# A change to a kernel

A Trainium2 kernel in raw Bass. Each change is traced through the code before it is run; then its result is given, and at the end why.

## The inputs

From the reference program:

~~~python
D_MODEL = 1024
BATCH = 1
SEQ = 1024
DEPTH = 1
DEC_BATCH = 8
DEC_SEQ = 16
PAST_LEN = 512
CHUNK = 64
Q_BLOCK = 128
EPS = 1e-6
M_HEAD_DIM = 64
M_INNER = D_MODEL
M_HEADS = M_INNER // M_HEAD_DIM
M_GROUPS = 4
M_HPG = M_HEADS // M_GROUPS
M_STATE = 128
CONV_W = 4
CONV_DIM = M_INNER + 2 * M_GROUPS * M_STATE
SB_HEAD_DIM = 64
SB_HEADS = D_MODEL // SB_HEAD_DIM
SB_WIDTH = SB_HEADS * SB_HEAD_DIM
SB_SCALE = SB_HEAD_DIM ** -0.5
D_FF = -(-8 * D_MODEL // (3 * 256)) * 256
PLE_DIM = 256
OFF_Z = 0
OFF_XBC = OFF_Z + M_INNER
OFF_DT = OFF_XBC + CONV_DIM
OFF_Q = OFF_DT + M_HEADS
OFF_K = OFF_Q + SB_WIDTH
OFF_V = OFF_K + SB_WIDTH
OFF_GA = OFF_V + SB_WIDTH
OFF_GB = OFF_GA + D_MODEL
IN_COLS = OFF_GB + D_MODEL
kernel_name = "ssd_stickbreaking_gated_hybrid_step"
~~~

The reference program's inputs, by name, type and shape:

~~~text
x_prompt: float32 [1, 1024, 1024]
x_sample: float32 [8, 16, 1024]
cache_k: float32 [1, 8, 16, 512, 64]
cache_v: float32 [1, 8, 16, 512, 64]
state_conv: float32 [1, 8, 3, 2048]
state_ssm: float32 [1, 8, 16, 64, 128]
p_prompt: float32 [1, 1, 1024, 256]
p_sample: float32 [1, 8, 16, 256]
norm_mix_g: float32 [1, 1024]
w_in: float32 [1, 1024, 8208]
conv_w: float32 [1, 4, 2048]
conv_b: float32 [1, 2048]
dt_bias: float32 [1, 16]
a_log: float32 [1, 16]
d_skip: float32 [1, 16]
mnorm_g: float32 [1, 1024]
w_a: float32 [1, 1024, 1024]
w_b: float32 [1, 1024, 1024]
w_out: float32 [1, 1024, 1024]
norm_ffn_g: float32 [1, 1024]
w_gate: float32 [1, 1024, 2816]
w_up: float32 [1, 1024, 2816]
w_down: float32 [1, 2816, 1024]
norm_ple_g: float32 [1, 1024]
w_ple_gate: float32 [1, 1024, 1024]
w_ple: float32 [1, 256, 1024]
final_norm_g: float32 [1024]
~~~

## The kernel

This version passes the check below. Parts that the changes do not touch are left out, as marked.

~~~python
import numpy as np
from contextlib import ExitStack
import concourse.bass as bass
from concourse import mybir
from concourse.alu_op_type import AluOpType as ALU
F32 = mybir.dt.float32
F32R = mybir.dt.float32r
BF16 = mybir.dt.bfloat16
ACT = mybir.ActivationFunctionType
ds = bass.ds
D, SEQ, NB, TD, PAST = 1024, 1024, 8, 16, 512
EPS = 1e-6
NEG = -1e30
P = 128
KT = D // P
ROWS = SEQ + NB * TD
RT = ROWS // P
RBN = 384
NRB = ROWS // RBN
PT = SEQ // P
HD, NH, NG, HPG, NS = 64, 16, 4, 4, 128
# ... lines 22 to 28 left out
OFF_Q = OFF_DT + NH
# ... lines 30 to 36 left out
START, DMA_HEAD = 1, 16
V_MIX, V_CW, V_CB, V_MN, V_FFN, V_PLE, V_ALL = 0, 8, 72, 88, 96, 104, 112
class Store:
    pass
class Steps:
    def __init__(self, sem):
        self.sem, self.base = sem, HEAD
    def body(self, i, per):
        self.i, self.per, self.pos = i, per, 0
    def mark(self, ins):
        ins.then_inc(self.sem, 1)
# ... lines 48 to 64 left out
class WeightStream:
    def __init__(self, S):
        self.S = S
    def load(self, sp, u0, per, i, src):
        S = self.S
# ... lines 70 to 73 left out
        S = self.S
# ... lines 75 to 77 left out
    def split_lo(self, dve, u0, per, i, last_block):
        S = self.S
        dve.wait_ge(S.hi_done, HEAD + u0 + 1 + i * per)
        dve.wait_ge(S.acc_done, last_block)
        dve.tensor_tensor(S.w_lo[u0 % 2][:, :], S.raw[u0 % 2][:, :], S.w_hi[u0 % 2][:, :].bitcast(F32),
                          ALU.subtract).then_inc(S.lo_done, 1)
def product_block(S, pe, slot, acc, rhs, rb, ready, free, kts=KT, more=None):
# ... lines 85 to 111 left out
def stage_prologue(nc, S, A, first_tiles):
    with ExitStack() as ctx:
        def sb(name, shape, dt=F32):
            return ctx.enter_context(nc.sbuf_tensor(name, shape, dt))
        sem = S.sem
# ... lines 117 to 132 left out
        with nc.Block() as block:
            @block.sync
            def _(sp):
                def rows_in(r):
                    src = A.x_prompt[0, r * P:(r + 1) * P, :] if r < PT else A.x_sample.rearrange("b t d -> (b t) d")
# ... lines 138 to 140 left out
                sp.dma_start(gain[:, :], A.norm_mix_g[0:1, :].to_broadcast([P, D])).then_inc(gain_in, 16)
# ... lines 142 to 150 left out
                for v, dst in ((A.dt_bias, S.dt_bias), (A.a_log, S.a_log), (A.d_skip, S.d_heads)):
                    sp.dma_start(dst[:, :], v[0:1, :].to_broadcast([P, NH])).then_inc(par_in, 16)
# ... lines 153 to 157 left out
            def _(pool):
                count = [0]
                def link(ins):
                    count[0] += 1
                    ins.then_inc(made, 1)
                    pool.wait_ge(made, count[0])
                def fill(t, v):
                    link(pool.memset(t, v))
                def sel(out, in_, op, fill_, base, pattern, cm):
                    link(pool.affine_select(out=out, in_=in_, compare_op=op, fill=fill_, base=base,
# ... lines 168 to 171 left out
                sel(S.tri[:, :], S.ones[:, :], ALU.is_ge, 0.0, 0, [[1, P]], -1)
# ... lines 173 to 176 left out
                link(pool.tensor_tensor(S.tri_s[:, :], S.tri[:, :], S.same_batch[:, :], ALU.mult))
                fill(S.tmp[:, :], 0.0)
                sel(S.tmp[:, :], S.tmp[:, :], ALU.is_gt, NEG, 0, [[-1, P]], 1)
                link(pool.tensor_copy(S.mask_p[:, :], S.tmp[:, :]))
                link(pool.tensor_copy(S.ident_b[:, :], S.ident[:, :]))
# ... lines 182 to 186 left out
                link(pool.tensor_tensor(mask_f[:, :], mask_f[:, :], mask_g[:, :], ALU.add))
                link(pool.tensor_scalar(mask_f[:, :], mask_f[:, :], 1.0, -NEG, ALU.subtract, ALU.mult))
                for j in range(2):
                    fill(S.mask_s[j][:, :], NEG)
                    link(pool.tensor_copy(S.mask_s[j][:, 64 * j:64 * j + 64], mask_f[:, :]))
# ... lines 192 to 228 left out
            def _(dve):
# ... lines 230 to 240 left out
                def low(r):
                    dve.wait_ge(hi_ev, r + 1)
                    cols = slice(r * P, (r + 1) * P)
                    dve.tensor_tensor(S.R0_lo[:, :, cols], pt[r % 3][:, :, :],
                                      S.R0_hi[:, :, cols].bitcast(F32), ALU.subtract).then_inc(lo_ev, 1)
# ... lines 246 to 276 left out
def double_units():
    out = []
    for t in range(PT):
# ... lines 280 to 293 left out
    _, t, s0, n, first, final = DU[d]
# ... lines 295 to 303 left out
O_BANKS = [("p", t) for t in range(5)] + [("s", 0)] + [("p", t) for t in range(5, PT)] + [("s", 1)]
# ... lines 305 to 353 left out
TP_PAIRS = len(KV) + NTP * (NH // 2 - 1) + len(TP[True])
# ... lines 355 to 362 left out
def stage_pairs(nc, S, A, b0, u0, tiles, next_tiles):
    N = NH // 2
    assert NTP % 2 == 0 and NO % 2 == 0 and NU % 4 == 0 and N % 2 == 0, (NTP, NO, NU)
    with ExitStack() as ctx:
        def sb(name, shape, dt=F32):
            return ctx.enter_context(nc.sbuf_tensor(name, shape, dt))
        sem = S.sem
# ... lines 370 to 417 left out
        with nc.Block() as block:
# ... lines 419 to 489 left out
            def _(pe):
# ... lines 491 to 568 left out
                def values(t, d):
# ... lines 570 to 586 left out
                    pe.matmul(o[:, 0:P], w0[:, 0, :], v_rows[t.par][:, PT, :], start=True, stop=False).then_inc(S.av_done, 1)
# ... lines 588 to 623 left out
            def _(act):
# ... lines 625 to 693 left out
                def sigmoids(t, u):
# ... lines 695 to 697 left out
                    act.activation(keep[u % 2][:, 0:n], zb[u % 2][:, 0:n], ACT.Sigmoid, scale=-SB_SCALE)\
# ... lines 699 to 701 left out
                    act.activation(wgt[u % 4][:, 0:n], zb[u % 2][:, 0:n], ACT.Sigmoid, scale=SB_SCALE)\
# ... lines 703 to 734 left out
            def _(dve):
                def low(buf, kind, rb, par, staged):
# ... lines 737 to 739 left out
                    dve.tensor_tensor(lo[:, cols], buf[:, :], hi[:, cols].bitcast(F32), ALU.subtract).then_inc(packed, 1)
# ... lines 741 to 753 left out
                def drain(t, ev):
# ... lines 755 to 768 left out
                    else:
                        if x == 0:
                            dve.wait_ge(o_stored, DMA_HEAD + 16 * t.i)
                        for h in range(2):
                            cols = slice(SEQ + 64 * x, SEQ + 64 * x + 64)
                            ins = dve.tensor_copy(
                                o_t[64 * h:64 * h + 64, cols].rearrange("p (b t) -> p b t", t=TD),
                                src[64 * h:64 * h + 64, 0:P].rearrange("p (b h t) -> p b h t", h=2, t=TD)[:, :, h, :])
                            if h == 1:
                                ins.then_inc(S.tp_drained, 1)
# ... lines 779 to 834 left out
def stage_steps(nc, S, A):
    with ExitStack() as ctx:
# ... lines 837 to 840 left out
        sem = S.sem
        dt_t = S.dt_t
        raw = sb("dt_raw", [P, RT, NH])
        mag = sb("dt_mag", [P, RT, NH])
        rate = sb("rate", [P, NH])
        tb, sums, ends, batch = bank("dt_rows"), bank("sums"), bank("ends"), bank("batch_ends")
        act_s, dve_s, pe_s = sem("dt_act"), sem("dt_dve"), sem("dt_pe")
        def over_tiles(v):
            return v.unsqueeze(1).to_broadcast([P, RT, NH])
        with nc.Block() as block:
            @block.tensor
            def _(pe):
# ... lines 853 to 856 left out
                n = PT * NH
                flat = S.dta[:, :, :].rearrange("p r h -> p (r h)")
                for out, m, m_s in ((sums, S.tri, S.tri_s), (ends, S.ones, S.same_batch)):
                    pe.matmul(out[:, 0:n], m[:, :], flat[:, 0:n], start=True, stop=True)
                    pe.matmul(out[:, n:n + NH], m_s[:, :], flat[:, n:n + NH], start=True, stop=True)
                for k in range(KT):
                    last = pe.matmul(batch[:, NB * k:NB * k + NB],
                                     dt_t[:, k * P:(k + 1) * P],
                                     S.same_batch[:, 0:P:TD], start=True, stop=True)
                last.then_inc(pe_s, 1)
            @block.scalar
            def _(act):
                act.activation(rate[:, :], S.a_log[:, :], ACT.Exp).then_inc(act_s, 1)
                act.wait_ge(dve_s, 2)
                act.activation(mag[:, :, :], mag[:, :, :], ACT.Exp, scale=-1.0).then_inc(act_s, 1)
                act.wait_ge(act_s, 2)
                act.activation(mag[:, :, :], mag[:, :, :], ACT.Ln, bias=1.0).then_inc(act_s, 1)
                act.wait_ge(pe_s, 2)
                act.activation(S.chunk_decay[:, :, :].rearrange("p r h -> p (r h)"), ends[:, 0:RT * NH], ACT.Exp)\
                   .then_inc(act_s, 1)
                act.activation(S.batch_decay[:, :, :].rearrange("p k b -> p (k b)"), batch[:, 0:KT * NB], ACT.Exp)\
                   .then_inc(act_s, 1)
                act.wait_ge(dve_s, 7)
                act.activation(S.dt_end[:, :, :], S.dt_end[:, :, :], ACT.Exp).then_inc(act_s, 1)
            @block.vector
            def _(dve):
                dve.wait_ge(pe_s, 1)
                dve.tensor_tensor(raw[:, :, :], tb[:, 0:32 * RT].rearrange("p (r c) -> p r c", c=32)[:, :, 0:NH],
                                  over_tiles(S.dt_bias[:, :]), ALU.add).then_inc(dve_s, 1)
                dve.wait_ge(dve_s, 1)
                dve.scalar_tensor_tensor(mag[:, :, :], raw[:, :, :], -1.0, raw[:, :, :], ALU.mult, ALU.max)\
                   .then_inc(dve_s, 1)
                dve.wait_ge(act_s, 3)
                dve.scalar_tensor_tensor(S.dt[:, :, :], raw[:, :, :], 0.0, mag[:, :, :], ALU.max, ALU.add)\
                   .then_inc(dve_s, 1)
                dve.wait_ge(dve_s, 3)
                dve.scalar_tensor_tensor(S.dta[:, :, :], S.dt[:, :, :], -1.0, over_tiles(rate[:, :]),
                                         ALU.mult, ALU.mult).then_inc(dve_s, 1)
                dve.wait_ge(dve_s, 4)
                dve.tensor_copy(dt_t[:, 0:D].rearrange("p (h d) -> p h d", h=NH),
# ... lines 897 to 902 stand in the diff
                                  S.dsum[:, :, :].rearrange("p r h -> p (r h)"), ALU.subtract).then_inc(dve_s, 1)
                dve.wait_ge(act_s, 6)
                dve.tensor_tensor(S.dt_end[:, :, :], S.dt_end[:, :, :], S.dt[:, :, :], ALU.mult).then_inc(dve_s, 1)
SSD_TP = ["hist", "tail", ("rows", 0)]
for _c in range(PT):
    SSD_TP += [("rows", _c + 1), ("h0", _c)]
SSD_TP.append("state")
SSD_ORDER = (2, 3, 0, 1)
SILU_AT = (6, 8, 10, 12)
NTP2 = len(SSD_TP)
PAD = 3
XW = PAD + SEQ
XP_COLS = XW + NB * (PAD + TD)
def stage_ssd(nc, S, A, b0, ba0, u0, t0, tiles, next_tiles):
    BPI, PER = 24, 8
    HC = HPG * HD
    with ExitStack() as ctx:
        def sb(name, shape, dt=F32):
            return ctx.enter_context(nc.sbuf_tensor(name, shape, dt))
        def bank(name):
            return ctx.enter_context(nc.psum_tensor(name, [P, 512], F32))
        sem = S.sem
        xp = S.stream
        sg = sb("sig", [P, ROWS])
        zt = sb("z_t", [P, 2, ROWS])
        gb = sb("gb_t", [P, 2, ROWS])
        var, root, newton, rs = [sb(f"y_{n}", [P, RT]) for n in ("var", "root", "newton", "rstd")]
        seg = [sb(f"seg{n}", [P, HPG, P]) for n in range(2)]
        grow = [sb(f"grow{n}", [P, 2, P]) for n in range(2)]
        dx = [sb(f"dx{n}", [P, HPG, HD]) for n in range(2)]
        dxe = [sb(f"dxe{n}", [P, HPG, HD]) for n in range(2)]
        b_rows = [sb(f"b_rows{n}", [P, NS]) for n in range(2)]
        cbm = sb("cb_masked", [P, P])
        off = sb("y_off", [P, 2, P])
        state = sb("state", [P, HPG, HD])
        state_out = sb("state_out", [P, 2, NS])
        h0 = sb("h0", [P, 2, NB, NS])
        h0_t = [sb(f"h0_t{n}", [P, 2 * P]) for n in range(NB)]
        b_blk = sb("b_blocks", [P, 2, NS])
        in_four, in_two = sb("batch_mod_four", [P, 4]), sb("batch_mod_two", [P, 2])
        hist = sb("hist", [P, 4, P])
        tail = sb("tail", [P, 4, PAD * (NB + 1)])
# ... lines 945 to 951 stand in the diff
        tp = [bank("stp0"), bank("stp1")]
        al, cbb, stb, yy = bank("decay_rows"), bank("cb"), bank("states"), bank("ys")
        hist_clear, hist_in, h0_in = sem("hist_clear"), sem("hist_in"), sem("h0_in")
        tail_st, state_st, h0_st, gb_st, y_st = sem("tail_st"), sem("state_st"), sem("h0_st"), sem("gb_st"), sem("y_st")
        front, yy_done, st_done, norm_done = sem("front_done"), sem("yy_done"), sem("st_done"), sem("norm_sum")
        e_done, sg_done, gb_done, sq_done, rt_done = sem("e_done"), sem("sg_done"), sem("gb_done"), sem("ysq_done"), sem("rt_done")
        seg_done, m_done, y_read, h_done, conv_done, silu_done = (
            sem("seg_done"), sem("m_done"), sem("y_read"), sem("h_done"), sem("conv_done"), sem("silu_done"))
        gate_mul, var_done, y_done, loaded, xl_done, st_read = (
            sem("gate_mul"), sem("var_done"), sem("y_done"), sem("g_loaded"), sem("xl_done"), sem("st_read"))
        silu_z, rec_done, spread_done = sem("silu_z"), sem("yrec_done"), sem("spread_done")
        sq_added = sem("ysq_added")
        S.y_stored = y_st
        def b_end(i, n):
            return HEAD + b0 + BPI * i + n + 1
        def a_end(i, n):
            return HEAD + ba0 + BPI * i + n + 1
        def tpv(i, ev):
            return HEAD + t0 + NTP2 * i + SSD_TP.index(ev) + 1
        def channels(i):
            return ((0, 2, i * HC), (2, 1, D + i * NS), (3, 1, D + NG * NS + i * NS))
        with nc.Block() as block:
            @block.sync
            def _(sp):
                for s in (gb_st, state_st, tail_st, y_st, h0_st):
                    sp.nop().then_inc(s, DMA_HEAD)
                def load_hist(i):
                    for t, n, c in channels(i):
                        sp.dma_start(hist[0:NB * PAD, t:t + n, :].rearrange("r t c -> r (t c)"),
                                     A.state_conv[0].rearrange("b s c -> (b s) c")[:, ds(c, n * P)]).then_inc(hist_in, 16)
                def load_h0(i):
                    sp.wait_ge(h0_st, DMA_HEAD + 32 * i)
                    for q in range(2):
                        sp.dma_start(h0[:, q, :, :], A.state_ssm[0, :, ds(4 * i + 2 * q, 2)]
                                     .rearrange("b h p n -> (h p) b n")).then_inc(h0_in, 16)
                def store_y(i):
                    sp.wait_ge(y_done, START + 2 * i + 2)
                    sp.dma_start(S.d_y[ds(2 * i, 2)].rearrange("k p n -> p k n"), y[:, 0:2, :]).then_inc(y_st, 16)
                def body(i, first, last):
                    def weight(j):
                        if j < 4:
                            src = tiles(i, j + 4)
                        else:
                            src = next_tiles[j - 4] if last else tiles(i + 1, j - 4)
                        S.W.load(sp, u0 + 4 + j, PER, i, src)
                    for j in range(2):
                        weight(j)
                    if not first:
                        store_y(i - 1)
                    for j in range(2, 4):
# ... lines 1002 to 1039 left out
            def _(pe):
# ... lines 1041 to 1051 left out
                def begin_front(i, c):
                    rows = slice(c * P, (c + 1) * P)
                    out = open_tp(i, ("rows", c))
                    if c == 0:
                        pe.wait_ge(silu_done, START + 4 * i + 4)
                        pe.wait_ge(loaded, i + 1)
# ... lines 1058 to 1062 left out
                    pe.wait_ge(seg_done, START + RT * i + c)
                    pe.wait_ge(e_done, START + RT * i + c)
                    for h in range(HPG):
                        pe.transpose(al[:, h * P:(h + 1) * P], dsg[:, c, h:h + 1].to_broadcast([P, P]), S.ident[:, :])
                    pe.matmul(cbb[:, 0:P], y[:, 2, rows], y[:, 3, rows], start=True, stop=True).then_inc(front, 1)
                def back(i, c):
                    rows = slice(c * P, (c + 1) * P)
                    pe.wait_ge(m_done, RT * i + c + 1)
                    pe.wait_ge(y_read, START + RT * i + c)
                    for h in range(HPG):
                        half = slice(64 * (h % 2), 64 * (h % 2) + 64)
                        pe.matmul(yy[half, (h // 2) * P:(h // 2 + 1) * P], dx[c % 2][:, h, :], seg[c % 2][:, h, :],
                                  start=True, stop=True)
                    if c < PT:
                        pe.wait_ge(h_done, PT * i + i + c + 1)
# ... lines 1078 to 1081 left out
                        last.then_inc(yy_done, 1)
# ... lines 1083 to 1092 left out
                    last.then_inc(yy_done, 1)
                    pe.wait_ge(h_done, PT * i + i + PT + 1)
# ... lines 1095 to 1100 left out
                    for q in range(2):
                        for r in range(4):
                            part = slice(32 * r, 32 * r + 32)
                            ins = pe.matmul((stb, cbb, al, yy)[r][:, 2 * q * NS:2 * (q + 1) * NS],
                                            dxe[c % 2][part, 2 * q:2 * q + 2, :].rearrange("p h d -> p (h d)"),
                                            b_blk[part, :, :].rearrange("p b n -> p (b n)"), start=True, stop=True)
                            if q == 1:
                                ins.then_inc(st_done, 1)
# ... lines 1109 to 1115 left out
                def norm_sums(i):
                    pe.wait_ge(sq_added, i + 1)
# ... lines 1118 to 1122 left out
                def spread(i):
                    pe.wait_ge(rec_done, 5 * i + 5)
                    for r in range(RT):
                        last = pe.transpose((al, cbb, stb)[r // 3][:, (r % 3) * P:(r % 3 + 1) * P],
                                            rs[:, r:r + 1].to_broadcast([P, P]), S.ident[:, :])
# ... lines 1128 to 1141 left out
                def rest(i):
# ... lines 1143 to 1150 left out
                    for c in range(RT):
                        product(i, 15 + c)
                        if c < PT:
# ... lines 1154 to 1164 left out
            def _(act):
                act.nop().then_inc(e_done, START)
                def split(i, j):
                    S.W.split_hi(act, u0 + j + 2, PER, i, b_end(i, 3 * j + 2))
                def copy_block(i, n):
# ... lines 1170 to 1172 left out
                    if q < 4:
# ... lines 1174 to 1178 left out
                        ins = act.activation(xp[:, q, PAD + rb * RBN:PAD + rb * RBN + m], src[:, 0:m], ACT.Copy)
                        if rb == 2:
                            ins = act.activation(
                                xp[:, q, XW:].rearrange("p (b s) -> p b s", b=NB)[:, :, PAD:],
                                src[:, m:].rearrange("p (b s) -> p b s", b=NB), ACT.Copy)
                    elif q < 6:
                        if n == 12:
                            act.wait_ge(norm_done, START + i)
                        ins = act.activation(zt[:, q - 4, rb * RBN:(rb + 1) * RBN], src, ACT.Copy)
                    else:
                        if n == 18:
                            act.wait_ge(gb_st, DMA_HEAD + 16 * i)
                        ins = act.activation(gb[:, q - 6, rb * RBN:(rb + 1) * RBN], src, ACT.Copy)
                    ins.then_inc(S.acc_read_a, 1)
                    if n % 3 == 2:
                        split(i, n // 3)
                def silu_sig(i, m):
                    act.wait_ge(conv_done, START + 4 * i + m + 1)
                    act.wait_ge(silu_done, START + 4 * i + m)
                    if m == 0:
                        act.wait_ge(silu_z, START + 2 * i)
                    act.activation(sg[:, :], y[:, SSD_ORDER[m], :], ACT.Sigmoid).then_inc(sg_done, 1)
                def z_sig(i, q):
                    act.wait_ge(silu_done, START + 4 * i + 4)
                    act.wait_ge(silu_z, START + 2 * i + q)
                    act.wait_ge(S.acc_read_a, a_end(i, 14 + 3 * q))
                    act.activation(sg[:, :], zt[:, q, :], ACT.Sigmoid).then_inc(sg_done, 1)
                def gb_sig(i, q):
                    act.wait_ge(S.acc_read_a, a_end(i, 20 + 3 * q))
                    act.activation(gb[:, q, :], gb[:, q, :], ACT.Sigmoid).then_inc(gb_done, 1)
                def squares(i, q):
                    act.wait_ge(gate_mul, START + 2 * i + q + 1)
                    act.activation(zt[:, q, :], y[:, q, :], ACT.Square).then_inc(sq_done, 1)
                def roots(i):
                    act.wait_ge(var_done, START + i + 1)
                    act.activation(root[:, :], var[:, :], ACT.Sqrt).then_inc(rt_done, 1)
# ... lines 1215 to 1226 stand in the diff
                        if n < 2 and not first:
                            squares(i - 1, n)
                        if n == 2 and not first:
                            roots(i - 1)
                        if n in SILU_AT:
                            silu_sig(i, SILU_AT.index(n))
                    exps(i, 0)
                    for c in range(RT):
                        copy_block(i, 15 + c)
                        if c + 1 < RT:
                            exps(i, c + 1)
                        if c in (3, 5):
                            z_sig(i, c // 2 - 1)
                        if c in (6, 8):
                            gb_sig(i, c // 2 - 3)
                body(0, True)
                with act.Fori(1, NG) as i:
                    body(i, False)
                squares(NG - 1, 0)
                squares(NG - 1, 1)
                roots(NG - 1)
            @block.vector
            def _(dve):
                for s in (conv_done, gate_mul, xl_done, y_read, y_done, seg_done, st_read, var_done):
                    dve.nop().then_inc(s, START)
                steps = S.dve_steps
                def link(ins):
                    pos = steps.mark(ins)
                    dve.wait_ge(steps.sem, steps.value(pos))
                def drain(i, ev):
                    dve.wait_ge(S.tp_done, tpv(i, ev))
                    return tp[SSD_TP.index(ev) % 2]
                def split(i, j):
                    S.W.split_lo(dve, u0 + j + 2, PER, i, b_end(i, 3 * j + 2))
                def group_vectors(i):
# ... lines 1262 to 1268 left out
                    dve.tensor_copy(heads[:, :, :, :], S.heads[:, :, :, ds(4 * i, 4)]).then_inc(loaded, 1)
                    dve.wait_ge(loaded, i + 1)
                def conv(i, m):
                    q = SSD_ORDER[m]
                    dve.wait_ge(S.acc_read_a, a_end(i, 3 * m + 2))
                    if q == 0:
                        dve.wait_ge(y_st, DMA_HEAD + 16 * i)
                    p_in = xp[:, q, :]
                    s_in = xp[:, q, XW:].rearrange("p (b s) -> p b s", b=NB)
                    p_out = y[:, q, 0:SEQ]
                    s_out = y[:, q, SEQ:].rearrange("p (b s) -> p b s", b=NB)
                    for t in range(4):
                        for out, src in ((p_out, p_in[:, t:t + SEQ]), (s_out, s_in[:, :, t:t + TD])):
                            w = cw[:, t, q:q + 1]
                            if t == 0:
                                ins = dve.tensor_scalar(out, src, w, cw[:, 4, q:q + 1], ALU.mult, ALU.add)
                            else:
                                dve.wait_ge(steps.sem, steps.value(steps.pos - 1))
                                ins = dve.scalar_tensor_tensor(out, src, w, out, ALU.mult, ALU.add)
                            if t == 3 and out is s_out:
                                ins.then_inc(conv_done, 1)
                            else:
                                steps.mark(ins)
                def tails(i):
                    dve.tensor_copy(tail[:, :, 0:PAD], xp[:, :, XW - PAD:XW])
                    src = xp[:, :, XW:].rearrange("p q (b s) -> p q b s", b=NB)[:, :, :, TD:]
                    dve.tensor_copy(tail[:, :, PAD:].rearrange("p q (b s) -> p q b s", b=NB), src).then_inc(xl_done, 1)
                    n = PAD * (NB + 1)
                    src = drain(i, "tail")
                    dve.wait_ge(tail_st, DMA_HEAD + 96 * i)
                    dve.tensor_copy(tail_t[:, :, :].rearrange("r q c -> r (q c)"), src[0:n, :]).then_inc(S.tp_drained, 1)
                def rows(i, c):
                    src = drain(i, ("rows", c))
                    dve.wait_ge(st_done, START + 12 * i + max(c - 1, 0))
                    x = src[:, 0:HC].rearrange("p (h d) -> p h d", h=HPG)
                    for dst, s in ((dx, dtg), (dxe, deg)):
                        dve.tensor_tensor(dst[c % 2][:, :, :], x,
                                          s[:, c, :].unsqueeze(2).to_broadcast([P, HPG, HD]), ALU.mult)
                    dve.tensor_copy(b_rows[c % 2][:, :], src[:, HC:HC + NS]).then_inc(S.tp_drained, 1)
                def decays(i, c):
# ... lines 1309 to 1326 stand in the diff
                    for q in range(2):
                        dve.scalar_tensor_tensor(y[:, q, rows_], y[:, q, rows_], dg[:, q:q + 1],
                                                 yy[:, q * P:(q + 1) * P], ALU.mult, ALU.add)
                    link(dve.tensor_tensor(off[:, :, :], yy[:, 2 * P:4 * P].rearrange("p (q n) -> p q n", q=2),
                                           grow[c % 2][:, :, :], ALU.mult))
                    dve.tensor_tensor(y[:, 0:2, rows_], y[:, 0:2, rows_], off[:, :, :], ALU.add).then_inc(y_read, 1)
                    dve.wait_ge(y_read, START + RT * i + c + 1)
                def advance(i, c):
                    link(dve.tensor_tensor(state[:, :, :], state[:, :, :],
                                           cdg[:, c, :].unsqueeze(2).to_broadcast([P, HPG, HD]), ALU.mult))
                    dve.wait_ge(st_done, START + 12 * i + c + 1)
                    dve.tensor_tensor(state[:, :, :], state[:, :, :],
                                      stb[:, 0:HC].rearrange("p (h d) -> p h d", h=HPG), ALU.add).then_inc(h_done, 1)
                def keep_h0(i, b):
                    src = drain(i, ("h0", b))
                    if b == 0:
                        dve.wait_ge(y_read, START + RT * i)
                    dve.tensor_copy(h0_t[b][:, :], src[:, 0:2 * P]).then_inc(S.tp_drained, 1)
                def norm_factors(i):
                    dve.wait_ge(norm_done, START + i + 1)
                    dve.tensor_scalar(var[:, :], yy[:, 0:RT], 1.0 / HC, EPS, ALU.mult, ALU.add).then_inc(var_done, 1)
                    dve.wait_ge(rt_done, i + 1)
                    inverse_root(dve, var[:, :], root[:, :], newton[:, :], rs[:, :], rec_done, 5 * i)
                def norm(i):
                    dve.wait_ge(spread_done, i + 1)
                    for rb in range(NRB):
                        cols = slice(rb * RBN, (rb + 1) * RBN)
                        for q in range(2):
                            ins = dve.scalar_tensor_tensor(y[:, q, cols], y[:, q, cols], mn[:, q:q + 1],
                                                           (al, cbb, stb)[rb][:, 0:RBN], ALU.mult, ALU.mult)
                    ins.then_inc(y_done, 2)
                def sample_states(i):
                    outputs(i, PT)
                    for q in range(2):
                        dve.wait_ge(silu_z, START + 2 * i + q + 1)
# ... lines 1362 to 1366 left out
                    for r in range(4):
                        dve.wait_ge(st_done, START + 12 * i + PT + r + 1)
                        for q in range(2):
                            for e in range(2):
                                b = 2 * r + e
                                ins = dve.scalar_tensor_tensor(
                                    h0[:, q, b, :], h0[:, q, b, :], bdg[:, q, b:b + 1],
                                    (stb, cbb, al, yy)[r][:, (2 * q + e) * NS:(2 * q + e + 1) * NS], ALU.mult, ALU.add)
                        ins.then_inc(st_read, 1)
# ... lines 1376 to 1381 left out
                def body(i, first):
                    steps.body(i, SSD_STEPS)
# ... lines 1384 to 1406 left out
                    for c in range(RT):
                        mix(i, c)
                        if c < PT:
# ... lines 1410 to 1414 left out
                        if c < PT:
                            outputs(i, c)
                            advance(i, c)
                        if c == PT - 1:
                            dve.tensor_tensor(b_blk[:, :, :], b_rows[PT % 2][:, :].unsqueeze(1).to_broadcast([P, 2, NS]),
                                              in_two[:, :].unsqueeze(2).to_broadcast([P, 2, NS]), ALU.mult)
# ... lines 1421 to 1427 left out
                steps.base += NG * SSD_STEPS
            @block.gpsimd
            def _(pool):
                pool.nop().then_inc(silu_z, START)
                pool.nop().then_inc(silu_done, START)
                with pool.Fori(0, NG) as i:
# ... lines 1434 to 1440 left out
                    pool.tensor_tensor(zt[:, 0, :], zt[:, 0, :], zt[:, 1, :], ALU.add).then_inc(sq_added, 1)
# ... lines 1442 to 1446 left out
    def sem(name):
        return S.sem(f"{tag}_{name}")
# ... lines 1449 to 1465 left out
def stage_attention_out(nc, S, A, b0, bv0, u0, tiles, next_tiles):
    with ExitStack() as ctx:
        sb, bank, sem = tools(nc, S, ctx, "a")
# ... lines 1469 to 1477 left out
        S.part_stored = stored
        with nc.Block() as block:
# ... lines 1480 to 1535 left out
            def _(dve):
                for m in range(KT):
# ... lines 1538 to 1540 left out
                    dve.tensor_tensor(S.R1_lo[:, m, :], first_src[m % 4][:, :], S.R1_hi[:, m, :].bitcast(F32),
                                      ALU.subtract).then_inc(lo_done, 1)
                with dve.Fori(0, KT // 2) as i:
                    for n in range(6):
# ... lines 1545 to 1551 left out
                        if n % 3 == 1:
                            dve.wait_ge(hi_done, 2 * i + KT + j + 1)
                            dve.tensor_tensor(flat_tile(S.R0_lo, 2 * i + j), src_t[j][:, :],
                                              flat_tile(S.R0_hi, 2 * i + j).bitcast(F32), ALU.subtract)\
# ... lines 1556 to 1558 left out
def stage_merge(nc, S, A, b0, bv0, u0, tiles, next_tiles):
    with ExitStack() as ctx:
        sb, bank, sem = tools(nc, S, ctx, "b")
# ... lines 1562 to 1567 left out
        with nc.Block() as block:
# ... lines 1569 to 1600 left out
            def _(dve):
                def low(i, n):
# ... lines 1603 to 1605 left out
                    dve.tensor_tensor(S.R1_lo[:, d, cols].rearrange("p a n -> p (a n)"), part[j][:, cols],
                                      S.R1_hi[:, d, cols].rearrange("p a n -> p (a n)").bitcast(F32),
                                      ALU.subtract).then_inc(lo_done, 1)
# ... lines 1609 to 1622 left out
def stage_out(nc, S, A, b0, bv0, u0, tiles, next_tiles):
    with ExitStack() as ctx:
        sb, bank, sem = tools(nc, S, ctx, "c")
# ... lines 1626 to 1631 left out
        S.x_stored = stored
        hi_done, lo_done, sq_done, ss_done, col_done, zeroed = (
            sem("hi"), sem("lo"), sem("sq"), sem("ss"), sem("col"), sem("zeroed"))
        with nc.Block() as block:
            @block.sync
            def _(sp):
                for s in stored:
                    sp.nop().then_inc(s, DMA_HEAD)
                def x_cols(i, j):
                    cols = ds((2 * i + j) * P, P)
                    sp.dma_start(xr[j][:, 0:PT, :], A.x_prompt[0].rearrange("(r p) c -> p r c", p=P)[:, :, cols])\
                      .then_inc(x_in[j], 16)
                    sp.dma_start(xr[j][:, PT, :], A.x_sample.rearrange("b t c -> (b t) c")[:, cols])\
# ... lines 1645 to 1667 left out
            def _(act):
                for s in (hi_done, sq_done):
                    act.nop().then_inc(s, START)
                with act.Fori(0, KT // 2) as i:
                    for n in range(6):
# ... lines 1673 to 1677 left out
                        act.activation(S.R0_hi[:, ds(2 * i + j, 1), cols].rearrange("p a n -> p (a n)"), xs[j][:, cols],
                                       ACT.Copy, scale=gcol[:, j:j + 1]).then_inc(hi_done, 1)
# ... lines 1680 to 1682 left out
            def _(dve):
                dve.nop().then_inc(lo_done, START)
                dve.memset(S.ss[:, :], 0.0).then_inc(zeroed, 1)
                with dve.Fori(0, KT // 2) as i:
# ... lines 1687 to 1690 left out
                    for n in range(6):
# ... lines 1692 to 1699 left out
                        dve.scalar_tensor_tensor(S.R0_lo[:, d, cols].rearrange("p a n -> p (a n)"), xs[j][:, cols],
                                                 gcol[:, j:j + 1],
                                                 S.R0_hi[:, d, cols].rearrange("p a n -> p (a n)").bitcast(F32),
                                                 ALU.mult, ALU.subtract).then_inc(lo_done, 1)
# ... lines 1704 to 1719 left out
def stage_ffn(nc, S, A, b0, bv0, u0, next_tiles):
    N = FT // 2
    with ExitStack() as ctx:
        sb, bank, sem = tools(nc, S, ctx, "f")
# ... lines 1724 to 1746 left out
        with nc.Block() as block:
# ... lines 1748 to 1814 left out
            def _(act):
# ... lines 1816 to 1853 left out
                for d in range(KT):
                    for rb in range(3):
# ... lines 1856 to 1859 left out
                        act.activation(S.R0_hi[:, d, rb_cols(rb)], x[:, d, rb_cols(rb)], ACT.Copy,
                                       scale=S.vec[:, V_PLE + d:V_PLE + d + 1]).then_inc(hi_done, 1)
# ... lines 1862 to 1865 left out
            def _(dve):
# ... lines 1867 to 1884 left out
                def lows(i, k):
                    for rb in range(3):
                        cols = rb_cols(rb)
                        dve.wait_ge(hi_done, 6 * i + 3 * k + rb + 1)
                        steps.mark(dve.tensor_tensor(act_lo[:, k, cols], hid[k][:, cols],
                                                     act_hi[:, k, cols].bitcast(F32), ALU.subtract))
# ... lines 1891 to 1898 left out
                def down(i, final=False):
                    b = HEAD + b0 + 12 + 36 * (i - 1) + (0 if final else 6)
                    for n in range(24):
# ... lines 1902 to 1907 left out
                        ins = dve.tensor_tensor(x[:, d, rb_cols(rb)], x[:, d, rb_cols(rb)],
                                                acc[slot("down", n)][:, 0:RBN], ALU.add)
                        ins.then_inc(S.acc_read_v, 1)
# ... lines 1911 to 1919 left out
                def low_last(n):
                    d, cols = n // 3, rb_cols(n % 3)
                    dve.wait_ge(hi_done, 6 * N + n + 1)
                    dve.scalar_tensor_tensor(S.R0_lo[:, d, cols], x[:, d, cols], S.vec[:, V_PLE + d:V_PLE + d + 1],
                                             S.R0_hi[:, d, cols].bitcast(F32), ALU.mult, ALU.subtract)\
# ... lines 1925 to 1966 left out
def stage_ple(nc, S, A, b0, bv0, u0):
    with ExitStack() as ctx:
        sb, bank, sem = tools(nc, S, ctx, "p")
# ... lines 1970 to 1981 left out
        with nc.Block() as block:
            @block.sync
            def _(sp):
                sp.dma_start(pr[:, 0:PT, :], A.p_prompt[0, 0].rearrange("(r p) c -> p r c", p=P)).then_inc(p_in, 16)
                sp.dma_start(pr[:, PT, :], A.p_sample[0].rearrange("b t c -> (b t) c")).then_inc(p_in, 16)
# ... lines 1987 to 2033 left out
            def _(dve):
# ... lines 2035 to 2039 left out
                for m in range(6):
                    dve.wait_ge(phi_done, m + 1)
                    cols = rb_cols(m // 2)
                    dve.tensor_tensor(p_lo[:, m % 2, cols], tp[m % 2][:, 0:RBN], p_hi[:, m % 2, cols].bitcast(F32),
                                      ALU.subtract).then_inc(plo_done, 1)
# ... lines 2045 to 2069 left out
def stage_final(nc, S, A):
    with ExitStack() as ctx:
        sb, bank, sem = tools(nc, S, ctx, "end")
# ... lines 2073 to 2080 left out
        with nc.Block() as block:
            @block.sync
            def _(sp):
                sp.dma_start(gain[:, :], A.final_norm_g.unsqueeze(0).to_broadcast([P, D])).then_inc(gain_in, 16)
                for r in range(RT):
                    sp.wait_ge(out_done, r + 1)
                    dst = A.y_prompt[0, r * P:(r + 1) * P, :] if r < PT else A.y_sample.rearrange("b t d -> (b t) d")
                    sp.dma_start(dst, out[r % 3][:, :]).then_inc(stored[r % 3], 16)
                for n in range(3):
                    sp.wait_ge(stored[n], 16 * (RT // 3))
            @block.tensor
            def _(pe):
                for r in range(RT):
                    if r >= 4:
                        pe.wait_ge(out_done, r - 3)
                    for k in range(KT):
                        last = pe.transpose(pt[r % 4][:, k * P:(k + 1) * P], S.x_t[:, k, r * P:(r + 1) * P], S.ident[:, :])
                    last.then_inc(t_done, 1)
            @block.scalar
            def _(act):
                for r in range(RT + 1):
                    if r < RT:
                        act.wait_ge(t_done, r + 1)
                        if r >= 1:
                            act.wait_ge(sq_done, r)
                        act.activation(junk[:, :], pt[r % 4][:, :], ACT.Square, accum_out=var[:, r:r + 1])\
                           .then_inc(sq_done, 1)
                    if r >= 1:
                        act.wait_ge(var_done, r)
                        act.activation(root[:, r - 1:r], rstd[:, r - 1:r], ACT.Sqrt).then_inc(root_done, 1)
            @block.vector
            def _(dve):
                dve.wait_ge(gain_in, 16)
                for m in range(RT + 1):
                    if m < RT:
                        dve.wait_ge(sq_done, m + 1)
                        dve.tensor_scalar(rstd[:, m:m + 1], var[:, m:m + 1], 1.0 / D, EPS, ALU.mult, ALU.add)\
                           .then_inc(var_done, 1)
                    if m >= 1:
                        r = m - 1
                        dve.wait_ge(root_done, r + 1)
                        dve.reciprocal(rstd[:, r:r + 1], root[:, r:r + 1]).then_inc(rec_done, 1)
                        dve.wait_ge(rec_done, r + 1)
                        if r >= 3:
# ... lines 2125 to 2131 stand in the diff
        def sb(name, shape, dt=F32):
            return ctx.enter_context(nc.sbuf_tensor(name, shape, dt))
        def sem(name):
            return ctx.enter_context(nc.semaphore(name))
        S.sem = sem
        S.W = WeightStream(S)
        def dram(name):
            return nc.dram_tensor(name, (KT, P, ROWS), F32).ap()
        S.d_gate_a, S.d_gate_b, S.d_o, S.d_y, S.d_part, S.d_x = [
            dram(n) for n in ("s_gate_a", "s_gate_b", "s_o", "s_y", "s_attention_part", "s_x")]
        S.acc_done, S.acc_read_a, S.acc_read_v = sem("acc_done"), sem("acc_read_a"), sem("acc_read_v")
        S.hi_done, S.lo_done, S.raw_in = sem("w_hi_done"), sem("w_lo_done"), [sem("raw_in0"), sem("raw_in1")]
        S.z_done, S.tp_done, S.av_done = sem("z_done"), sem("tp_done"), sem("av_done")
        S.kk_done, S.gg_done, S.o_read = sem("keep_done"), sem("grab_done"), sem("o_read")
        S.tp_drained, S.p_done, S.pw_done = sem("tp_drained"), sem("left_done"), sem("weights_done")
        S.dve_steps = Steps(sem("dve_steps"))
        S.raw = [sb(f"w_raw{n}", [P, D]) for n in range(2)]
        S.w_hi = [sb(f"w_hi{n}", [P, D], F32R) for n in range(2)]
        S.w_lo = [sb(f"w_lo{n}", [P, D], F32R) for n in range(2)]
        S.R0_hi, S.R0_lo = sb("operand0_hi", [P, KT, ROWS], F32R), sb("operand0_lo", [P, KT, ROWS], F32R)
        S.ident, S.ones = sb("ident", [P, P]), sb("ones", [P, P])
        S.ident_b, S.mask_p = sb("ident_bf16", [P, P], BF16), sb("mask_prompt", [P, P], BF16)
        S.mask_s = [sb(f"mask_sample{n}", [P, P], BF16) for n in range(2)]
        S.tri, S.tri_s, S.same_batch = sb("tri", [P, P]), sb("tri_sample", [P, P]), sb("same_batch", [P, P])
        S.vec = sb("vectors", [P, V_ALL])
# ... lines 2157 to 2162 stand in the diff
            return wsrc(w_in, (OFF_K, OFF_V, OFF_GA, OFF_Q)[j] + i * P)
        def ssd_tiles(i, j):
            at = (OFF_XBC + D + i * P, OFF_XBC + D + NG * NS + i * P, OFF_XBC + 2 * i * P, OFF_XBC + (2 * i + 1) * P,
                  OFF_Z + 2 * i * P, OFF_Z + (2 * i + 1) * P, OFF_GB + 2 * i * P, OFF_GB + (2 * i + 1) * P)
            return wsrc(w_in, at[j])
        def by_two(w):
            return lambda i, j: wsrc(w, (2 * i + j) * P)
        a_t, b_t, c_t = by_two(w_a), by_two(w_b), by_two(w_out)
        first = [pair_tiles(0, 0), pair_tiles(0, 1), pair_tiles(0, 3), pair_tiles(1, 0)]
        ssd_first = [ssd_tiles(0, j) for j in range(4)]
        up_first = [wsrc(w, f * P) for f in range(2) for w in (A.w_gate[0], A.w_up[0])]
        def four(t):
            return [t(0, 0), t(0, 1), t(1, 0), t(1, 1)]
        with ExitStack() as tmp:
            S.tmp = tmp.enter_context(nc.sbuf_tensor("mask_tmp", [P, P], F32))
            stage_prologue(nc, S, A, first)
        dt_tile = wsrc(w_in, OFF_DT)
        u = b = ba = bv = 0
        with ExitStack() as pairs:
            S.v_rows = [pairs.enter_context(nc.sbuf_tensor(f"v_rows{n}", [P, RT, P], F32)) for n in range(2)]
            S.dt_t = S.v_rows[0][:, :, :].rearrange("p r c -> p (r c)")
            stage_pairs(nc, S, A, b, u, pair_tiles, [pair_tiles(NH // 2 - 1, 2), dt_tile] + ssd_first)
            u, b, ba, t0 = 4 * NH // 2 + 1, (4 * NH // 2 + 1) * NRB, (4 * NH // 2 + 1) * NRB, TP_PAIRS
            stage_steps(nc, S, A)
        S.o_in = [sem(f"o_in{n}") for n in range(4)]
        S.stream = ctx.enter_context(nc.sbuf_tensor("stream", [P, 4, XP_COLS], F32))
        stage_ssd(nc, S, A, b, ba, u, t0, ssd_tiles, four(b_t))
        u, b = u + 8 * NG, b + 8 * NRB * NG
        S.ss = ctx.enter_context(nc.sbuf_tensor("sq_sums", [P, ROWS], F32))
        with ExitStack() as two:
            S.R1_hi = two.enter_context(nc.sbuf_tensor("operand1_hi", [P, KT, ROWS], F32R))
            S.R1_lo = two.enter_context(nc.sbuf_tensor("operand1_lo", [P, KT, ROWS], F32R))
            tiles, blocks = KT, KT * NRB
            stage_attention_out(nc, S, A, b, bv, u, b_t, four(a_t))
            stage_merge(nc, S, A, b + blocks, bv + blocks, u + tiles, a_t, four(c_t))
# ... lines 2198 to 2208 left out
_OUTS = [((1, SEQ, D), "y_prompt"), ((NB, TD, D), "y_sample"),
         ((1, 1, NH, SEQ, HD), "new_k_prompt"), ((1, 1, NH, SEQ, HD), "new_v_prompt"),
         ((1, 1, 3, XBC), "new_conv_prompt"), ((1, 1, NH, HD, NS), "new_ssm_prompt"),
         ((1, NB, NH, TD, HD), "new_k_sample"), ((1, NB, NH, TD, HD), "new_v_sample"),
         ((1, NB, 3, XBC), "new_conv_sample"), ((1, NB, NH, HD, NS), "new_ssm_sample")]
# ... lines 2214 to 2229 left out
~~~

## The check

Each version is built for the chip and then run in the instruction-level simulator with its race detector on. The run must end, and the outputs must be finite and agree with the reference within bounds. A version can fail by a data race, a semaphore race, a deadlock, NaN or inf, wrong values, a read of memory that it has not written, or a refusal by the build. The simulator fills memory that was never written with NaN and refuses most reads of bytes that still belong to an earlier tile. The race detector takes semaphore waits and drains, with what follows from them, as order. Queue order serves between TensorE's matmuls and transposes, except in the row-tile case below; on another engine it does not order a compute instruction's write after an earlier compute instruction's read, whatever the distance. It also counts as data races, when nothing orders them, two engines on one PSUM bank and 32-partition quadrant, reads included; two matmuls from different row tiles of one tiling mode into one bank and quadrant; and two Pool instructions in which different Q7 cores both read or both write the same 16 partitions, the cores being counted from each operand's start partition. A wait on an engine's compute instruction covers its earlier compute instructions. Most reads of SBUF or PSUM bytes last written under another tensor's name are refused, padding included.

## Change 1, to the kernel above

~~~diff
--- before.py
+++ after.py
@@ -897,6 +897,7 @@
                                 S.dta[:, PT, :].unsqueeze(2).to_broadcast([P, NH, HD])).then_inc(dve_s, 1)
                 dve.wait_ge(pe_s, 2)
                 dve.tensor_copy(S.dsum[:, :, :].rearrange("p r h -> p (r h)"), sums[:, 0:RT * NH]).then_inc(dve_s, 1)
+                dve.tensor_scalar(S.minus_dsum[:, :, :].rearrange("p r h -> p (r h)"), sums[:, 0:RT * NH], -1.0, None, ALU.mult)
                 dve.wait_ge(dve_s, 6)
                 dve.wait_ge(act_s, 4)
                 dve.tensor_tensor(S.dt_end[:, :, :].rearrange("p r h -> p (r h)"), ends[:, 0:RT * NH],
@@ -945,7 +946,7 @@
         tail_t = sb("tail_t", [PAD * (NB + 1), 4, P])
         cw = sb("taps_and_bias", [P, 5, 4])
         heads = sb("group_head_values", [P, 5, RT, HPG])
-        dtg, _, dsg, deg, cdg = [heads[:, n, :, :] for n in range(5)]
+        dtg, minus_dsg, dsg, deg, cdg = [heads[:, n, :, :] for n in range(5)]
         bdg, dg, mn = sb("g_bdecay", [P, 2, NB]), sb("g_d", [P, 2]), sb("g_mn", [P, 2])
         y = sb("conv_out", [P, 4, ROWS])
         acc = [bank("sacc0"), bank("sacc1")]
@@ -1215,12 +1216,17 @@
                 def exps(i, c):
                     act.wait_ge(front, RT * i + c + 1)
                     act.wait_ge(y_read, START + max(c - 1, 0) + RT * i)
-                    act.wait_ge(seg_done, START + RT * i + c + 1)
+                    act.wait_ge(loaded, i + 1)
+                    if c >= 2:
+                        act.wait_ge(yy_done, RT * i + c - 1)
                     rows = al[:, :].rearrange("p (q h n) -> p q h n", q=2, h=2)
                     for h in range(2):
                         half = slice(64 * h, 64 * h + 64)
                         act.activation(grow[c % 2][half, :, :], rows[half, :, h, :], ACT.Exp)
-                    act.activation(seg[c % 2][:, :, :], seg[c % 2][:, :, :], ACT.Exp).then_inc(e_done, 1)
+                    for h in range(HPG):
+                        ins = act.activation(seg[c % 2][:, h, :], al[:, h * P:(h + 1) * P], ACT.Exp,
+                                             bias=minus_dsg[:, c, h:h + 1])
+                    ins.then_inc(e_done, 1)
                 def body(i, first):
                     for n in range(15):
                         copy_block(i, n)
@@ -1309,18 +1315,14 @@
                     dve.wait_ge(front, RT * i + c + 1)
                     if c >= 1:
                         dve.wait_ge(m_done, RT * i + c)
-                    if c >= 2:
-                        dve.wait_ge(yy_done, RT * i + c - 1)
-                    dve.tensor_tensor(cbm[:, :], cbb[:, 0:P], (S.tri if c < PT else S.tri_s)[:, :], ALU.mult)
-                    s = seg[c % 2]
-                    link(dve.tensor_tensor(s[:, :, :], al[:, :].rearrange("p (h n) -> p h n", h=HPG),
-                                           dsg[:, c, :].unsqueeze(2).to_broadcast([P, HPG, P]), ALU.subtract))
-                    dve.tensor_scalar(s[:, :, :], s[:, :, :], 0.0, None, ALU.min).then_inc(seg_done, 1)
+                    dve.tensor_tensor(cbm[:, :], cbb[:, 0:P], (S.tri if c < PT else S.tri_s)[:, :], ALU.mult)\
+                       .then_inc(seg_done, 1)
                 def mix(i, c):
                     dve.wait_ge(e_done, START + RT * i + c + 1)
                     s = seg[c % 2]
-                    dve.tensor_tensor(s[:, :, :], s[:, :, :], cbm[:, :].unsqueeze(1).to_broadcast([P, HPG, P]),
-                                      ALU.mult).then_inc(m_done, 1)
+                    dve.wait_ge(seg_done, START + RT * i + c + 1)
+                    dve.scalar_tensor_tensor(s[:, :, :], s[:, :, :], 1.0, cbm[:, :].unsqueeze(1).to_broadcast([P, HPG, P]),
+                                             ALU.min, ALU.mult).then_inc(m_done, 1)
                 def outputs(i, c):
                     rows_ = slice(c * P, (c + 1) * P)
                     dve.wait_ge(yy_done, RT * i + c + 1)
@@ -2125,7 +2127,7 @@
                             dve.wait_ge(stored[r % 3], 16 * (r // 3))
                         dve.scalar_tensor_tensor(out[r % 3][:, :], pt[r % 4][:, :], rstd[:, r:r + 1], gain[:, :],
                                                  ALU.mult, ALU.mult).then_inc(out_done, 1)
-SSD_STEPS = 54
+SSD_STEPS = 45
 def hybrid_step(nc, A):
     S = Store()
     with ExitStack() as ctx:
@@ -2157,6 +2159,7 @@
         S.dt_bias, S.a_log, S.d_heads, S.d_chan = sb("dt_bias", [P, NH]), sb("a_log", [P, NH]), sb("d_heads", [P, NH]), sb("d_chan", [P, KT])
         S.heads = sb("head_values", [P, 5, RT, NH])
         S.dt, S.dta, S.dsum, S.dt_end, S.chunk_decay = [S.heads[:, n, :, :] for n in range(5)]
+        S.minus_dsum = S.dta
         S.batch_decay = sb("batch_decay", [P, KT, NB])
         w_in, w_a, w_b, w_out = A.w_in[0], A.w_a[0], A.w_b[0], A.w_out[0]
         def pair_tiles(i, j):
~~~

### Trace

1. The hunks in order.
 - `stage_steps` DVE: a new `tensor_scalar` from PSUM bank `sums`, columns 0:144, into `S.minus_dsum`, with no increment.
 - `stage_ssd`: slot 1 of `heads` gets the name `minus_dsg`.
 - `exps`: the wait on `seg_done` c+1 goes. Waits on `loaded` and, for c >= 2, `yy_done` come. One in-place Exp over `seg` becomes four Exps from bank `al` with a `[P,1]` bias.
 - `decays`: the `yy_done` wait, the subtract (`link`) and the min go. `seg_done` moves to the `cbm` multiply.
 - `mix`: a `seg_done` wait is added, and the multiply becomes min with 1.0, then multiply.
 - `SSD_STEPS` goes from 54 to 45.
 - `S.minus_dsum = S.dta`.

2. Does the new write to `S.dta` overrun a reader? The readers of `S.dta` are the `sums` and `ends` matmuls (`flat`) and the DVE copy into `dt_t`. The write stands after `dve.wait_ge(pe_s, 2)`. The second `pe_s` increment is on the last `batch` matmul, and a wait on an engine's instruction covers the earlier ones, so both matmul groups have finished. That last matmul reads `dt_t`, written by the copy carrying the fifth `dve_s`. The PE wait for that copy is in left-out lines 853–856. With it, the DVE read of `dta` is ordered too, through PE. `S.dta` itself was waited for at `dve_s` 4. No printed line reads `S.dta` as the old value afterwards.

3. Does the unmarked write reach its readers? The next DVE increment is the seventh `dve_s`, on the `dt_end` subtract. ACT waits for `dve_s` 7 before the last Exp, and DVE then waits for `act_s` 6. The unmarked write is therefore covered inside the block. The count to 7 is undisturbed, since the new line adds no increment. The read of `sums` meets ACT only on `ends` and `batch`, which are other banks. The instruction takes one PSUM input and writes fp32 SBUF, so it is legal.

4. `minus_dsg` is slot 1 of `heads`, filled by `dve.tensor_copy(heads..., S.heads[..., ds(4 * i, 4)]).then_inc(loaded, 1)`. Slot 1 of `S.heads` is `S.dta`, which now holds minus the running sums. `act.wait_ge(loaded, i + 1)` orders the fill before the bias read. Could group i+1 refill `heads` too early? `mix(i, 8)` waits for `e_done` START+9i+9, whose increment is on the last of four Exps, before DVE reaches the next group. The bias is fp32 `[P,1]` in SBUF. The Trainium skill's ScalarE page allows a per-partition pointer operand for bias and PSUM inputs, so the Exp is legal.

5. Is `seg[c % 2]` free when ACT writes it?
 - c=0 of group 0: no reader exists.
 - c=2: `yy_done` must reach 9i+1, the increment of `back(i, 0)`, which read `seg[0]`.
 - c=8: it must reach 9i+7, from `back(i, 6)`.
 - c=0 and c=1 of group 1: `y_read` must reach START+9, and that increment comes from `outputs(0, 8)`, which waited for `yy_done` 9. So the `seg` reads in `back` of 7 and 8 are complete.
 - DVE's access in `mix(c-2)` precedes `back(c-2)` by `m_done`.
 The new `yy_done` wait replaces the one removed from `decays`.

6. Is `al` safe? `front` is incremented by the matmul after the four transposes, so ACT reads finished rows. `begin_front(c+1)` waits for `e_done` START+9i+c+1, after the last Exp of c; that also covers the two `grow` Exps ahead of it. DVE no longer reads `al` in `decays`, so dropping the `seg_done` wait leaves no ACT/DVE pair on that bank between `exps` and `decays`. The overwrite of `al` in `back(i, 8)` for sample states follows `m_done` 9i+9, hence `e_done` of c=8.

7. `cbm` and `cbb`. `decays(c)` reads `cbb` and increments `seg_done`; `begin_front(c+1)` waits for that before rewriting `cbb`. `mix` waits for `seg_done` START+9i+c+1, so its read of `cbm` follows the write. The write at c >= 1 waits for `m_done` 9i+c, after `mix(c-1)` read it. At c=0 of a later group, `front` comes from PE after `back(i-1, 8)` waited for `m_done`. This closes.

8. Step count and progress. Each `decays` loses one `link`: 9 trips per group, and 54 - 9 = 45. The other `link` and `mark` calls are unchanged. Could the new waits form a cycle? `exps(c)` needs `yy_done` of `back(c-2)`, while its existing `y_read` wait already needs `outputs(c-2)`, which needs the same `back`. No new dependency arises.

9. Values. Previously `seg` held min(`al` - `dsg`, 0), so the Exp input was never positive. Now the Exp input is `dsum[n] - dsum[p]` with no clamp. `S.dta` is -dt·rate, negative, and `sums` uses `S.tri`, kept where column is at least partition, so `dsum` falls along the 128 rows. For n < p, the half that `cbm` masks, the difference is positive. At n=0, p=127 it is the sum of 127 values of dt·exp(a_log).

10. Can that Exp overflow? fp32 exp passes its largest finite value near 88.7. Reaching it takes a mean dt·rate of about 0.70 per row. With rate 1, a softplus of an input near zero gives 0.69 and sits on the edge; with rate 8, a mean dt of 0.087 suffices. There are 16 heads and 8 prompt tiles, so one fast head is enough. The ranges of `a_log` and `dt_bias` come from `setup_inputs`, which is not printed, so overflow is likely but not certain.

11. Does the later min rescue it? In `mix`, min(inf, 1.0) is 1.0, and times a masked `cbm` of 0 gives 0; the kept half has exp <= 1 up to rounding. The final values would be right. But the Exp writes inf into `seg` before `mix` reads it, and the check fails on inf on the way as well as in an output. The `grow` Exps take `dsum` itself, non-positive, and stay finite. Sample tile c=8 restarts its sums every 16 rows, so the risk is mostly in tiles 0 to 7.

12. Weighing. The ordering closes throughout: `seg` by `yy_done` and `y_read`, `al` by `e_done`, `S.dta` by `pe_s`. The one fault is the clamp moved past the exponential, which lets inf appear in `seg` in the masked half, as early as `exps(0, 0)` where a head decays fast. It depends on the input ranges and on the check seeing an intermediate inf. The forecast is a failure by inf, with a pass as the serious alternative if the decays are mild.

Verdict before the run: it produces NaN or inf (chance of passing: 42 in 100).

### Result

The version produced NaN or inf.

~~~text
NonfiniteError: dt.float32@decay_rows_set+256:[[512, 128], [1, 128]]_acted has 443 nonfinite elements, 2.703857421875%
~~~

## Trying a fix

Step 10 found it: `decay_rows_set+256` is bank `al` from column 256, the block of h=2; `_acted` is the Exp's own result, and 443 of 128 × 128 elements is 2.7%. The bound must come before the Exp: DVE takes min(`al`, `dsg`), the bias still subtracts.

~~~diff
--- before.py
+++ after.py
@@ -1218,6 +1218,5 @@
                     act.wait_ge(y_read, START + max(c - 1, 0) + RT * i)
                     act.wait_ge(loaded, i + 1)
-                    if c >= 2:
-                        act.wait_ge(yy_done, RT * i + c - 1)
+                    act.wait_ge(seg_done, START + RT * i + c + 1)
                     rows = al[:, :].rearrange("p (q h n) -> p q h n", q=2, h=2)
                     for h in range(2):
@@ -1225,5 +1224,5 @@
                         act.activation(grow[c % 2][half, :, :], rows[half, :, h, :], ACT.Exp)
                     for h in range(HPG):
-                        ins = act.activation(seg[c % 2][:, h, :], al[:, h * P:(h + 1) * P], ACT.Exp,
+                        ins = act.activation(seg[c % 2][:, h, :], seg[c % 2][:, h, :], ACT.Exp,
                                              bias=minus_dsg[:, c, h:h + 1])
                     ins.then_inc(e_done, 1)
@@ -1316,6 +1315,9 @@
                     if c >= 1:
                         dve.wait_ge(m_done, RT * i + c)
-                    dve.tensor_tensor(cbm[:, :], cbb[:, 0:P], (S.tri if c < PT else S.tri_s)[:, :], ALU.mult)\
-                       .then_inc(seg_done, 1)
+                    if c >= 2:
+                        dve.wait_ge(yy_done, RT * i + c - 1)
+                    dve.tensor_tensor(cbm[:, :], cbb[:, 0:P], (S.tri if c < PT else S.tri_s)[:, :], ALU.mult)
+                    dve.tensor_tensor(seg[c % 2][:, :, :], al[:, :].rearrange("p (h n) -> p h n", h=HPG),
+                                      dsg[:, c, :].unsqueeze(2).to_broadcast([P, HPG, P]), ALU.min).then_inc(seg_done, 1)
                 def mix(i, c):
                     dve.wait_ge(e_done, START + RT * i + c + 1)
~~~

The Exp input becomes min(`al`, `dsg`) - `dsg`, never positive, so no result exceeds 1 beyond rounding. `seg_done` again separates DVE and ACT on `al`, and `yy_done` moves to DVE, now the first writer of `seg`. No count changes: the min needs no `link`, so 45 stands, and no memory or semaphore is added. The remaining risk is a fault in the `S.dta` reuse that the early stop hid. Chance of passing: 92 in 100.

The patched version passed the check.

The run confirms that taking the min before the Exp is enough, and that the `S.dta` reuse passes; the patched version was not run on a chip. It cures the fault. It gives up reading `al` directly in the Exp: DVE reads that bank again, and `exps`, `grow` included, waits for `seg_done` c+1 as before the change. The 1.0 clamp in `mix` is now nearly idle.

## Why change 1 failed

The deciding rule is the check's: an inf in an intermediate fails, even where a later mask would remove it. Before the change, `ALU.min` with 0.0 stood ahead of the Exp and kept every argument at or below zero. On a chip (not run) the printed arithmetic gives min(inf, 1.0) = 1, times a masked `cbm` of 0, so outputs should stay right: only the checker objects.

The trace in hindsight. The forecast was right. Steps 9 to 11 decided it and hold. The result settles step 10's open doubt: the inputs, whose ranges are not printed, do drive at least one head past the limit. It also settles step 11's reading that an intermediate inf fails the check even though the later min would mask it. Step 2 rested on the left-out lines 853–856 for the PE wait. The patched version keeps `minus_dsum` and its bias, so its pass agrees with steps 2 to 4. It does not test the looser order of steps 5 and 6, because it moves the `yy_done` wait back to DVE and restores the `seg_done` wait in `exps`.

To carry over. When a clamp moves from before an exponential to after it, bound the argument over the whole tile, masked half included: a later min and mask can restore the values, but not the intermediate that a finiteness check reads.
